# A change to a kernel

A Trainium2 kernel in Tile. Each change is traced through the code before it is run; then its result is given, and at the end why.

## The inputs

From the reference program:

~~~python
D_MODEL = 1024
BATCH = 1
SEQ = 256
DEPTH = 2
GRID_W = 64
CTX_LEN = 256
N_MIXERS = 3
N_MOD = 9
NORM_EPS = 1e-6
D_FF = 2816
FFT_GROUPS = 8
FFT_GROUP_W = D_MODEL // FFT_GROUPS
RET_HEADS = D_MODEL // 256
RET_DK = D_MODEL // RET_HEADS
RET_DV = 2 * RET_DK
RET_HK = RET_HEADS * RET_DK
RET_HV = RET_HEADS * RET_DV
RET_CHUNK = 128
ROPE_BASE = 10000.0
ROPE_FREQS = RET_DK // 4
S5_GROUP = 16
S5_GROUPS = D_MODEL // S5_GROUP
S5_STATE = 64
S5_DT_MIN = 0.001
S5_DT_MAX = 0.1
S5_C_STD = 0.5
N_FNET = (DEPTH + 2) // N_MIXERS
N_RET = (DEPTH + 1) // N_MIXERS
N_S5 = DEPTH // N_MIXERS
HEAD_DIM = 64
Q_BLOCK = 128
RWKV_HEADS = 8
RWKV_WIDTH = RWKV_HEADS * HEAD_DIM
RWKV_DECAY_RANK = 64
RWKV_ICLR_RANK = 64
RWKV_GATE_RANK = 128
RWKV_GN_EPS = 64e-5
NSA_Q_HEADS = 8
NSA_KV_GROUPS = 2
NSA_CMP_LEN = 32
NSA_CMP_STRIDE = 16
NSA_CMP_HIDDEN = 256
NSA_SEL_BLOCK = 64
NSA_SEL_TOPN = 16
NSA_WINDOW = 512
NSA_FORCE_SCORE = 1e9
SWA_Q_HEADS = 8
SWA_KV_HEADS = 2
SWA_WINDOW = 128
def setup_inputs(seed=0):
    out = dict(first_inputs(seed))
    for name, value in second_inputs(seed + 1).items():
        if name != "x":
            out[name + "_2"] = value
    return out
def setup_inputs(seed=0):
    import zlib
    import numpy as np
    out = dict(_drawn_inputs(seed))
    spreads = {}
    factors = {'norm_g': 2.728,
     'ln2_w_2': 3.001,
     'lnf_w_2': 2.851,
     'rwkv_k_k_2': 5.284,
     'rwkv_ln_w_2': 4.086,
     'rwkv_ln_b_2': 3.875,
     'nsa_pe_k_2': 6.996,
     'swa_sinks_2': 5.882}
    for name, (base, spread) in spreads.items():
        noise = np.random.default_rng([zlib.crc32(name.encode()), seed]).standard_normal(out[name].shape)
        drawn = base * np.exp(spread * noise) if base else spread * noise
        out[name] = jnp.asarray(drawn.astype(out[name].dtype))
    for name, factor in factors.items():
        out[name] = (out[name] * factor).astype(out[name].dtype)
    return out
~~~

## The kernel

This version passes the check below. Parts that the changes do not touch are left out, as marked.

~~~python
import math
from contextlib import ExitStack
import concourse.bass as bass
import concourse.tile as tile
from concourse import mybir
F32 = mybir.dt.float32
F32R = mybir.dt.float32r
I32 = mybir.dt.int32
U32 = mybir.dt.uint32
AF = mybir.ActivationFunctionType
ALU = mybir.AluOpType
AX = mybir.AxisListType
PSUM = bass.MemoryType.PSUM
DRAM = bass.MemoryType.DRAM
D = 1024
KC = 8
N = 256
EPS = 1e-6
def wtiles(w, cols):
    import numpy as np
    k, m = w.shape
    t = w.reshape(k // 128, 128, m // cols, cols).transpose(2, 1, 0, 3)
    return np.ascontiguousarray(t.reshape(m // cols, 128, k // 128 * cols))
def fmaj(v):
    import numpy as np
    t = np.asarray(v)
    t = t.reshape(t.shape[:-1] + (t.shape[-1] // 128, 128))
    return np.ascontiguousarray(np.moveaxis(t, -1, 0))
# ... lines 29 to 63 left out
    same = q[:, None] // 32 == q[None, :] // 32
# ... lines 65 to 81 left out
def layouts(a):
# ... lines 83 to 109 left out
    o["vecs"] = np.pad(v, ((0, 0), (0, 0), (0, 66 - v.shape[2])))
    o["low"] = np.concatenate([np.concatenate([a["rwkv_w2_2"], a["rwkv_a2_2"]], 1), a["rwkv_g2_2"]], 2)
    pe = np.stack([a["nsa_pe_k_2"], a["nsa_pe_v_2"]], 1)
    o["pe"] = pe.reshape(2, 2, 16, 128).transpose(0, 3, 1, 2)
# ... lines 114 to 121 left out
    o["wq"] = np.stack([wtiles(a["peer_wq_2"][i], 128) for i in range(2)])
    o["subk"] = a["peer_subkeys_2"].transpose(0, 4, 1, 2, 3).reshape(2, 128, 16, 128)
    o["ln2"] = a["ln2_w_2"].reshape(2, 8, 128).transpose(0, 2, 1)
    o["lnf"] = fmaj(a["lnf_w_2"])
    o["rel_bias"] = a["rel_bias_2"]
    for i in range(2):
# ... lines 128 to 130 left out
class Kern:
    def __init__(self, tc, I, out, tap=None, parts=3):
        self.parts = parts
        self.tc, self.nc, self.I, self.out = tc, tc.nc, I, out
        self._tap = tap
        self.n = 0
    def tap(self, name, ap):
        if self._tap is not None:
            self._tap(self, name, ap)
    def nm(self, s):
        self.n += 1
        return f"{s}_{self.n}"
    def t(self, pool, shape, tag, dt=F32, bufs=None):
        if bufs is None:
            return pool.tile(shape, dt, tag=tag, name=self.nm(tag))
        return pool.tile(shape, dt, tag=tag, name=self.nm(tag), bufs=bufs)
    def ps(self, tag="mm", shape=(128, 512)):
        bufs = self.banks[tag]
        return self.psum.tile(list(shape), F32, tag=tag, name=self.nm("ps" + tag), bufs=bufs)
    def load(self, pool, shape, tag, src, bufs=None, eng=None):
        x = self.t(pool, shape, tag, bufs=bufs)
        (eng or self.nc.sync).dma_start(out=x, in_=src)
        return x
    def split(self, src, hi, lo):
        self.nc.scalar.copy(out=hi, in_=src)
        self.nc.vector.tensor_tensor(out=lo, in0=src, in1=hi.bitcast(F32), op=ALU.subtract)
    def wsplit(self, src, cols, k=KC):
        raw = self.t(self.wp, [128, 2048], "wraw")
        self.nc.sync.dma_start(out=raw[:, : k * cols], in_=src)
        hi = self.t(self.wp, [128, 2048], "whi", F32R, bufs=2)
        lo = self.t(self.wp, [128, 2048], "wlo", F32R, bufs=2)
        self.split(raw[:, : k * cols], hi[:, : k * cols], lo[:, : k * cols])
        v = lambda x: x[:, : k * cols].rearrange("p (k c) -> p k c", k=k)
        return v(hi), v(lo)
    def mm3(self, out, wh, wl, xh, xl, first, last):
        mm = self.nc.tensor.matmul
        mm(out, lhsT=wh, rhs=xh, start=first, stop=False)
        mm(out, lhsT=wl, rhs=xh, start=False, stop=False)
        mm(out, lhsT=wh, rhs=xl, start=False, stop=last)
    def rinv(self, pool, h, nt, ones, nch, eps):
        nc = self.nc
        ps = self.ps("st")
        for c in range(nch):
            sq = self.t(pool, [128, 512], "sq", bufs=2)
            nc.scalar.activation(sq[:, :nt], h(c), AF.Square)
            nc.tensor.matmul(ps[:, :nt], lhsT=ones, rhs=sq[:, :nt], start=(c == 0), stop=(c == nch - 1))
        return self.rsqrt2(pool, ps[:, :nt], nt, eps)
    def rsqrt2(self, pool, v, nt, eps):
        nc = self.nc
        z = self.t(pool, [128, 512], "rz", bufs=1)
        w = self.t(pool, [128, 512], "rw", bufs=1)
        r = self.t(pool, [128, 512], "rr", bufs=1)
        nc.scalar.activation(z[:, :nt], v, AF.Abs_reciprocal_sqrt, bias=self.cst(eps))
        nc.vector.tensor_tensor(out=w[:, :nt], in0=z[:, :nt], in1=z[:, :nt], op=ALU.mult)
        nc.vector.scalar_tensor_tensor(out=w[:, :nt], in0=v, scalar=eps, in1=w[:, :nt], op0=ALU.add, op1=ALU.mult)
        nc.vector.scalar_tensor_tensor(out=r[:, :nt], in0=w[:, :nt], scalar=-3.0, in1=z[:, :nt], op0=ALU.add, op1=ALU.mult)
        return r[:, :nt]
    def cst(self, v):
        if v not in self.csts:
            x = self.cp.tile([128, 1], F32, tag=f"cst{len(self.csts)}", name=self.nm("cst"))
            self.nc.vector.memset(x, v)
            self.csts[v] = x
        return self.csts[v]
    def mods(self, l, i):
# ... lines 195 to 197 left out
        for s in need:
            ms.append(self.b1.tile([128, 8], F32, tag=f"m{l}_{i}_{s}", name=self.nm("m")))
        self.m[l, i] = ms
        def chunk(c):
            w = self.load(self.mp, [128, D], "wmod", self.I["w_modT"][l, i, c], bufs=3)
            for s in need:
                junk = self.t(self.mp, [128, D], "junk", bufs=1)
                nc.vector.scalar_tensor_tensor(out=junk, in0=w, scalar=1.0, in1=self.sc[s], op0=ALU.mult, op1=ALU.mult,
                                               accum_out=ms[s][:, c : c + 1])
            if c == 7:
                for s in need:
                    nc.vector.tensor_tensor(out=ms[s], in0=ms[s], in1=self.bmod[:, l, i, :], op=ALU.add)
                self.mod_done(l, i, need)
        return [lambda c=c: chunk(c) for c in range(8)]
    def mod_done(self, l, i, need):
        nc = self.nc
        for s in need:
            m = self.m[l, i][s]
            if i in (1, 4, 7):
                nc.vector.tensor_scalar(m, m, 1.0, -0.5, op0=ALU.add, op1=ALU.mult)
                nc.vector.tensor_tensor(out=m, in0=m, in1=self.ng[:, l, i // 3, :], op=ALU.mult)
            elif i in (2, 8):
                nc.vector.tensor_scalar(m, m, 0.5, None, op0=ALU.mult)
    def pump(self, n):
        for _ in range(n):
            if self.todo:
                self.todo.pop(0)()
# ... lines 225 to 238 left out
    def ffn(self, l, f, ns):
# ... lines 240 to 245 left out
        with tc.tile_pool(name=self.nm("ffn"), bufs=1) as fp:
            gh = self.t(fp, [128, 11, 512], "gh", F32R)
            gl = self.t(fp, [128, 11, 512], "gl", F32R)
            for half in range(2):
                for j in range(11):
                    wh, wl = self.wsplit(self.I["ffn_in"][2 * l + f, half * 11 + j], 256)
                    pa, pb = self.ps(), self.ps()
                    for c in range(KC):
                        for p, o in ((pa, 0), (pb, 128)):
                            self.mm3(p[:, :nt], wh[:, c, o : o + 128], wl[:, c, o : o + 128], xh[:, c, :nt], xl[:, c, :nt],
                                     c == 0, c == KC - 1)
                    sa = self.t(fp, [128, 512], "sa", bufs=2)
                    nc.scalar.activation(sa[:, :nt], pa[:, :nt], AF.Silu)
                    nc.vector.tensor_tensor(out=sa[:, :nt], in0=sa[:, :nt], in1=pb[:, :nt], op=ALU.mult)
                    self.split(sa[:, :nt], gh[:, j, :nt], gl[:, j, :nt])
# ... lines 261 to 268 left out
    def resid(self, p, gate, dc, ns):
        for s in range(ns):
            hs = self.h[:, dc, s * N : s * N + N]
            self.nc.vector.scalar_tensor_tensor(out=hs, in0=p[:, s * N : s * N + N], scalar=gate[s][:, dc : dc + 1], in1=hs,
                                                op0=ALU.mult, op1=ALU.add)
    def fourier(self, l):
        nc, tc = self.nc, self.tc
        xh, xl = self.xh, self.xl
        with tc.tile_pool(name="four", bufs=1) as fp:
            cw = self.load(fp, [128, 256], "cw", self.I["dft_w"])
            cn = self.load(fp, [128, 4, N], "cn", self.I["dft_n"].rearrange("p (a n) -> p a n", a=4))
            def group(k, u):
                pq = self.t(fp, [128, 4, 256], "pq", bufs=2)
                for half in range(2):
                    p = self.ps()
                    for j in range(2):
                        tt = 2 * half + j
                        nc.tensor.matmul(p[:, j * 256 : j * 256 + 256], lhsT=u[:, tt * 128 : tt * 128 + 128], rhs=cw,
                                         start=True, stop=True)
                    nc.scalar.copy(out=pq[:, 2 * half : 2 * half + 2, :], in_=p.rearrange("p (a n) -> p a n", a=2))
                f = self.ps()
# ... lines 290 to 329 left out
    def retention(self, l):
# ... lines 331 to 333 left out
        with tc.tile_pool(name="ret", bufs=1) as rp:
            lg = self.log_gamma(rp)
            rope = self.load(rp, [128, 4, N], "rope", self.I["rope"].rearrange("p (a n) -> p a n", a=4))
            dist = self.load(rp, [128, 4, 2, N], "dist", self.I["dist"].rearrange("p (a b n) -> p a b n", a=4, b=2))
            self.modnorm(l, 3, 2, lambda c, xn: self.split(xn, xh[:, c, :], xl[:, c, :]))
            def rotate(p, dst, par, scale):
                cs, sn = rope[:, 2 * par, :], rope[:, 2 * par + 1, :]
                a = self.t(rp, [128, N], "ra", bufs=2)
                b = self.t(rp, [128, N], "rb", bufs=2)
                stt(out=a, in0=p, scalar=scale, in1=cs, op0=ALU.mult, op1=ALU.mult)
                stt(out=b[0:64], in0=p[64:128], scalar=scale, in1=sn[64:128], op0=ALU.mult, op1=ALU.mult)
                stt(out=b[64:128], in0=p[0:64], scalar=scale, in1=sn[0:64], op0=ALU.mult, op1=ALU.mult)
                nc.gpsimd.tensor_tensor(out=dst, in0=a, in1=b, op=ALU.add)
            def project(hd):
                qT = self.t(rp, [128, 2, N], "qT", bufs=2)
                kT = self.t(rp, [128, 2, 512], "kT", bufs=2)
                V = self.t(rp, [128, 4, 512], "V", bufs=2)
                G = self.t(rp, [128, 4, N], "G", bufs=2)
# ... lines 352 to 384 left out
            def attend(hd, qT, kT, V, G):
                lf, lb = lg[:, hd : hd + 1], lg[:, 4 + hd : 5 + hd]
                M = self.t(rp, [128, 4, N], "M", bufs=2)
# ... lines 388 to 404 left out
                O = self.t(rp, [128, 4, N], "O", bufs=1)
# ... lines 406 to 425 left out
            def output(hd, oh, ol):
                for t in range(2):
                    wh, wl = self.wsplit(self.I["ret_out"][hd, t], 512, 4)
                    for o in range(4):
                        p = self.ps()
                        for c in range(4):
                            self.mm3(p[:, :N], wh[:, c, o * 128 : o * 128 + 128], wl[:, c, o * 128 : o * 128 + 128],
                                     oh[:, c, :], ol[:, c, :], c == 0, c == 3)
                        self.resid(p, self.m[l, 5], 4 * t + o, 1)
# ... lines 435 to 441 left out
    def block1(self):
        nc, tc, I = self.nc, self.tc, self.I
        self.k["ones_dv"] = self.load(self.b1, [128, 128], "ones_dv", I["ones_dv"])
        h = self.h = self.t(self.b1, [128, KC, 512], "h")
        nc.sync.dma_start(out=h[:, :, 0:N], in_=I["xT"])
        with tc.tile_pool(name="wp", bufs=3) as self.wp:
            mp = ExitStack()
            self.mp = mp.enter_context(tc.tile_pool(name="mp", bufs=1))
# ... lines 450 to 455 left out
            nc.sync.dma_start(out=h[:, :, N:], in_=I["ctxT"])
            self.bmod = self.load(self.b1, [128, 2, 9, 8], "bmod", I["b_mod"])
            self.ng = self.load(self.b1, [128, 2, 3, 8], "ng", I["norm_g"])
            self.xh = self.t(self.b1, [128, 8, 512], "xh", F32R)
            self.xl = self.t(self.b1, [128, 8, 512], "xl", F32R)
# ... lines 461 to 478 left out
            r = self.rinv(self.b1, lambda c: h[:, c, :N], N, self.k["ones_d"], KC, EPS)
            fg = self.load(self.b1, [128, 8], "fg", I["final_g"])
            nc.vector.tensor_scalar(fg, fg, -0.5, None, op0=ALU.mult)
        self.x = self.xs.enter_context(tc.tile_pool(name="xp", bufs=1, side="right")).tile([128, KC, N], F32, name="x_res")
# ... lines 483 to 486 left out
    def w2(self, src, cols, tag="w2"):
        x = self.t(self.p2, [128, 1024], tag, bufs=self.NW2 if tag == "w2" else 2)
        self.nc.sync.dma_start(out=x[:, :cols], in_=src)
        return x[:, :cols]
    def proj(self, src, a, n, rhs, tag="mm", wtag="w2"):
        out = []
        for g in range(0, n, 4):
            m = min(4, n - g)
            p = self.ps(tag)
            for q in range(m):
                w = self.w2(src[a + g + q], 1024, wtag).rearrange("p (k m) -> p k m", k=8)
                for c in range(KC):
                    self.nc.tensor.matmul(p[:, q * 128 : q * 128 + 128], lhsT=w[:, c], rhs=rhs[:, c, :], start=(c == 0), stop=(c == KC - 1))
            out.append((a + g, m, p.rearrange("p (c t) -> p c t", c=4)[:, :m, :]))
        return out
    def small(self, shape, tag, bufs=2):
        return self.t(self.p2, shape, tag, bufs=bufs)
    def rsq(self, v, eps, dst, z):
        nc = self.nc
        nc.scalar.activation(z, v, AF.Abs_reciprocal_sqrt, bias=self.cst(eps))
        nc.vector.tensor_tensor(out=dst, in0=z, in1=z, op=ALU.mult)
        nc.vector.scalar_tensor_tensor(out=dst, in0=v, scalar=eps, in1=dst, op0=ALU.add, op1=ALU.mult)
        nc.vector.scalar_tensor_tensor(out=dst, in0=dst, scalar=-3.0, in1=z, op0=ALU.add, op1=ALU.mult)
    def norm2(self, j, w, dst, tag="t4", ps="mm"):
        nc = self.nc
        X = self.x[:, :, j * 128 : j * 128 + 128]
        sq = self.t(self.p2, [128, 8, 128], tag, bufs=self.NT4 if tag == "t4" else 2)
        nc.scalar.activation(sq, X, AF.Square)
        ps = self.ps(ps)[:, :128]
        for c in range(KC):
            nc.tensor.matmul(ps, lhsT=self.k["ones_d"], rhs=sq[:, c, :], start=(c == 0), stop=(c == KC - 1))
        r = self.small([128, 128], "nr" + tag, 1)
        self.rsq(ps, EPS, r, self.small([128, 128], "nz" + tag, 1))
        for c in range(KC):
            nc.vector.scalar_tensor_tensor(out=dst[:, c, :], in0=X[:, c, :], scalar=w[:, c : c + 1], in1=r,
                                           op0=ALU.mult, op1=ALU.mult)
    def t4(self):
        x = self.t(self.p2, [128, 8, 128], "t4", bufs=self.NT4)
        return x[:, :4], x[:, 4:]
    def phase_a(self, l, j):
        nc, I = self.nc, self.I
# ... lines 528 to 530 left out
        mm = nc.tensor.matmul
        act = nc.scalar.activation
        if j == 0:
            self.layer_consts(l)
        L = self.lc
        uT = self.small([128, 8, 128], "uT", 1)
        self.norm2(j, L["ln1"], uT)
        self.tap(f"u{l}{j}", uT)
        RW = self.small([128, 14, 129], "RW", 1)
# ... lines 540 to 561 left out
        NQ = self.small([128, 4, 128], "NQ", 1)
# ... lines 563 to 569 left out
        SQ = self.small([128, 4, 128], "SQ", 1)
        nc.scalar.mul(SQ, p, 0.125)
        p = self.ps("mm")
# ... lines 573 to 576 left out
        V = self.small([128, 384], "V", 2)
        nc.vector.tensor_copy(V, p[:, :384])
        self.V = self.V + [V] if j else [V]
        GT = self.small([128, 8, 3], "GT", 1)
        act(GT, p[:, 384:408].rearrange("p (h b) -> p h b", h=8), AF.Sigmoid)
        OA = self.rwkv(l, j, RW)
        self.tap(f"oa{l}{j}", OA)
        OB, OC = NQ, SQ
# ... lines 585 to 587 left out
        MG = self.small([128, 8, 128], "MG", 1)
        GA = self.small([128, 8, 128], "GA", 1)
        for a, m, p in self.proj(I["w_f"][l], 27, 8, uT):
            act(GA[:, a - 27 : a - 23], p, AF.Sigmoid)
        for b, o in ((2, OC), (1, OB), (0, OA)):
            for q in range(2):
                if b:
                    sg = self.small([128, 4, 128], "sg", 1)
                    ((_, _, p),) = self.proj(I["w_f"][l], 27 + 8 * b + 4 * q, 4, uT)
                    act(sg, p, AF.Sigmoid)
                else:
                    sg = GA[:, 4 * q : 4 * q + 4]
                p = self.ps("mm")
                for d in range(4):
# ... lines 602 to 605 left out
                p = p.rearrange("p (d t) -> p d t", d=4)
                mg = MG[:, 4 * q : 4 * q + 4]
                if b == 2:
                    tt(out=mg, in0=sg, in1=p, op=ALU.mult)
                else:
                    tt(out=sg, in0=sg, in1=p, op=ALU.mult)
                    tt(out=mg, in0=mg, in1=sg, op=ALU.add)
        for a, m, p in self.proj(I["w_out"][l], 0, 8, MG):
            X = self.x[:, a : a + m, js]
            tt(out=X, in0=X, in1=p, op=ALU.add)
        self.tap(f"xa{l}{j}", self.x[:, :, js])
    def layer_consts(self, l):
        nc, I = self.nc, self.I
        v = self.load(self.p2, [128, 66], "lc", I["vecs"][l], bufs=2)
        off, d = 0, {}
        for name, n in (("ln1", 8), ("mu", 14), ("w0", 4), ("a0", 4), ("k_k", 4), ("k_a", 4), ("r_k", 4), ("ln_w", 4), ("ln_b", 4)):
            d[name] = v[:, off : off + n]
            off += n
        nc.vector.tensor_scalar(d["ln1"], d["ln1"], -0.5, None, op0=ALU.mult)
        nc.vector.tensor_scalar(d["ln_w"], d["ln_w"], -0.5, None, op0=ALU.mult)
        d["pe"] = self.load(self.p2, [128, 2, 16], "pe", I["pe"][l], bufs=1)
        d["cw2"] = self.load(self.p2, [128, 2, 2, 64], "cw2", I["cw2"][l], bufs=1)
        sk = self.small([128, 8], "sink", 1)
        nc.sync.dma_start(out=sk, in_=I["sinks"][l : l + 1, :].broadcast_to([128, 8]))
        d["sink"] = sk
        self.lc = d
    def rwkv(self, l, j, RW):
        nc, I, L = self.nc, self.I, self.lc
        tt, stt, ts = nc.vector.tensor_tensor, nc.vector.scalar_tensor_tensor, nc.vector.tensor_scalar
        mm = nc.tensor.matmul
        act = nc.scalar.activation
        B4 = [128, 4, 128]
        bc = lambda v: v[:, :, None].to_broadcast(B4)
        k = self.k
        d0, d1 = self.t4()
        d2, d3 = self.t4()
        for (a, m), d in zip(((12, 2), (4, 4), (0, 4), (8, 4)), (d0, d1, d2, d3)):
            tt(out=d[:, :m], in0=RW[:, a : a + m, 0:128], in1=RW[:, a : a + m, 1:129], op=ALU.subtract)
            for i in range(m):
                z = RW[:, a + i, 1:129]
                stt(out=z, in0=d[:, i], scalar=L["mu"][:, a + i : a + i + 1], in1=z, op0=ALU.mult, op1=ALU.add)
        r, kz, v = RW[:, 0:4, 1:129], RW[:, 4:8, 1:129], RW[:, 8:12, 1:129]
        wa, zg = RW[:, 12, 1:129], RW[:, 13, 1:129]
        th = self.small([128, 128], "th", 1)
        act(th[0:64], wa[0:64], AF.Tanh)
        act(th[64:128], wa[64:128], AF.Copy)
        sgz = self.small([128, 128], "sgz", 1)
        act(sgz, zg, AF.Sigmoid)
        low = self.w2(I["low"][l], 1024)
        pw, pa, pg = self.ps("mm"), self.ps("ch"), self.ps("mm")
        for f in range(4):
            fs = slice(f * 128, f * 128 + 128)
            mm(pw[:, fs], lhsT=low[0:64, fs], rhs=th[0:64], start=True, stop=True)
            mm(pa[:, fs], lhsT=low[64:128, fs], rhs=th[64:128], start=True, stop=True)
            mm(pg[:, fs], lhsT=low[:, 512 + f * 128 : 640 + f * 128], rhs=sgz, start=True, stop=True)
        lw, a = self.t4()
        for f in range(4):
            fs = slice(f * 128, f * 128 + 128)
            act(lw[:, f], pw[:, fs], AF.Sigmoid, bias=L["w0"][:, f : f + 1])
            act(a[:, f], pa[:, fs], AF.Sigmoid, bias=L["a0"][:, f : f + 1])
        g = self.small(B4, "rg", 1)
        nc.scalar.copy(out=g, in_=pg.rearrange("p (f t) -> p f t", f=4))
        cw, en = self.t4()
        for f in range(4):
            nc.vector.tensor_tensor_scan(cw[:, f], k["reset"], lw[:, f], 0.0, op0=ALU.mult, op1=ALU.add)
        tt(out=lw, in0=cw, in1=lw, op=ALU.subtract)
        EH = math.exp(-0.5)
        act(lw, lw, AF.Exp, scale=-EH)
        act(en, cw, AF.Exp, scale=EH)
        act(cw, cw, AF.Exp, scale=-EH)
        WC = self.small([128, 4, 4], "WC", 1)
        nc.vector.tensor_copy(WC, cw[:, :, 31::32])
        kk, sq = self.t4()
        tt(out=kk, in0=kz, in1=bc(L["k_k"]), op=ALU.mult)
        act(sq, kk, AF.Square)
        p = self.ps("mm")
        mm(p, lhsT=k["blk1"], rhs=sq.rearrange("p f t -> p (f t)"), start=True, stop=True)
        sm = sq.rearrange("p f t -> p (f t)")
        ts(sm, p, 1e-12, None, op0=ALU.max)
        rk, t = self.t4()
        rk = rk.rearrange("p f t -> p (f t)")
        self.rsq(sm, 0.0, rk, t.rearrange("p f t -> p (f t)"))
        stt(out=kk.rearrange("p f t -> p (f t)"), in0=rk, scalar=-0.5, in1=kk.rearrange("p f t -> p (f t)"), op0=ALU.mult, op1=ALU.mult)
        stt(out=t, in0=a, scalar=-1.0, in1=bc(L["k_a"]), op0=ALU.add, op1=ALU.mult)
        stt(out=kz, in0=t, scalar=1.0, in1=kz, op0=ALU.add, op1=ALU.mult)
        AR = self.small([128, 4, 2, 128], "AR", 1)
        tt(out=AR[:, :, 0, :], in0=lw, in1=kk, op=ALU.mult)
        tt(out=AR[:, :, 1, :], in0=cw, in1=r, op=ALU.mult)
        be, ka = self.small(B4, "be", 1), self.small(B4, "ka", 1)
        tt(out=a, in0=a, in1=kk, op=ALU.mult)
        tt(out=be, in0=a, in1=en, op=ALU.mult)
        tt(out=ka, in0=kz, in1=en, op=ALU.mult)
        Ld = self.small([128, 8, 32], "Ld", 1)
        for half in range(2):
            p = self.ps("mm").rearrange("p (h s) -> p h s", h=4)
            rs = slice(64 * half, 64 * half + 64)
            for f in range(4):
                mm(p[:, f], lhsT=AR[rs, f, 0, :], rhs=be[rs, f, :], start=True, stop=True)
            for c in range(4):
                cs = slice(32 * c, 32 * c + 32)
                tt(out=Ld[cs, half::2, :], in0=p[cs, :, cs], in1=k["low32"][cs, None, :].to_broadcast([32, 4, 32]),
                   op=ALU.mult)
        LP = self.t(self.p2, [128, 32, 32], "t4", bufs=self.NT4)
        src = Ld.rearrange("p h s -> p s h")[:, :, :, None].to_broadcast([128, 32, 8, 4])
        nc.vector.transpose(LP.rearrange("p a b -> p (a b)"), src)
        nc.vector.memset(LP.rearrange("p a b -> p (a b)")[:, 0::33], 1.0)
        TP = self.small([128, 32, 8], "TP", 1)
        nc.vector.tensor_copy(TP, k["negi"])
        for q in range(31, -1, -1):
            w = 32 - q
            tmp = self.small([128, 8, 32], "tmp", 2)
            tt(out=tmp[:, :, :w], in0=TP[:, q:, :].rearrange("p s t -> p t s"),
               in1=LP[:, q, q:][:, None, :].to_broadcast([128, 8, w]), op=ALU.mult)
            nc.vector.tensor_reduce(out=TP[:, q, :], in_=tmp[:, :, :w], axis=AX.X, op=ALU.add, negate=True)
        TQ = self.small([128, 8, 32], "TQ", 1)
        nc.vector.transpose(TQ.rearrange("p a b -> p (a b)"), TP.rearrange("p s t -> p t s"))
        TT = self.TT
        for c in range(4):
            cs = slice(32 * c, 32 * c + 32)
            nc.vector.tensor_copy(TT[cs, :, cs].rearrange("p h (u t) -> p h u t", u=4),
                                  TQ[cs].rearrange("p t (h u) -> p h u t", h=8))
        tm = []
        for i, s in enumerate((lambda f: AR[:, f, 0, :], lambda f: be[:, f, :], lambda f: ka[:, f, :], lambda f: v[:, f, :])):
            p = self.ps("mm")
            for f in range(4):
                nc.tensor.transpose(p[:, f * 128 : f * 128 + 128], s(f), k["ident"])
            x = self.small([128, 512], f"tm{i}", 1)
            nc.scalar.copy(out=x, in_=p)
            tm.append(x)
        At, Bt, Kt, Vt = tm
        LK = [self.t(self.p2, [128, 4, 2, 128], "t4", bufs=self.NT4) for _ in range(2)]
        for hf in range(2):
            rs = slice(64 * hf, 64 * hf + 64)
            for q in range(2):
                p = self.ps("mm")
                for i in range(2):
                    f = 2 * q + i
                    mm(p[:, i * 256 : i * 256 + 256], lhsT=ka[rs, f, :], rhs=AR[rs, f].rearrange("p b t -> p (b t)"), start=True, stop=True)
                tt(out=LK[hf][:, 2 * q : 2 * q + 2].rearrange("p h b t -> p h (b t)"), in0=p.rearrange("p (h t) -> p h t", h=2),
                   in1=k["up2"][:, None, :].to_broadcast([128, 2, 256]), op=ALU.mult)
        LB = self.t(self.p2, [128, 2, 4, 128], "t4", bufs=self.NT4)
        for hf in range(2):
            rs = slice(64 * hf, 64 * hf + 64)
            p = self.ps("mm")
            for f in range(4):
                mm(p[:, f * 128 : f * 128 + 128], lhsT=be[rs, f, :], rhs=AR[rs, f, 1, :], start=True, stop=True)
            tt(out=LB[:, hf], in0=p.rearrange("p (h t) -> p h t", h=4), in1=k["up2"][:, None, 128:].to_broadcast(B4), op=ALU.mult)
        p = self.ps("mm")
        for hd in range(8):
            mm(p[64 * (hd % 2) : 64 * (hd % 2) + 64, hd // 2 * 128 : hd // 2 * 128 + 128], lhsT=At[:, hd * 64 : hd * 64 + 64],
               rhs=TT[:, hd, :], start=True, stop=True)
        TA = self.small(B4, "TA", 1)
        nc.scalar.copy(out=TA, in_=p.rearrange("p (f t) -> p f t", f=4))
        p = self.ps("mm")
        for hd in range(8):
            mm(p[:, hd * 64 : hd * 64 + 64], lhsT=LK[hd % 2][:, hd // 2, 0, :], rhs=Vt[:, hd * 64 : hd * 64 + 64], start=True, stop=True)
        G = self.small([128, 512], "tm0", 1)
        nc.scalar.copy(out=G, in_=p)
        p = self.ps("mm")
        for hd in range(8):
            mm(p[:, hd * 64 : hd * 64 + 64], lhsT=TT[:, hd, :], rhs=G[:, hd * 64 : hd * 64 + 64], start=True, stop=True)
        TG = self.small([128, 512], "TG", 1)
        nc.scalar.mul(TG, p, -1.0)
        if j == 0:
            S = self.small(B4, "S", 2)
            nc.gpsimd.memset(S, 0.0)
        else:
            S = self.S
        SA = TG
        Y = self.small(B4, "Y", 1)
        for c in range(4):
            cs = slice(32 * c, 32 * c + 32)
            py = self.ps("ch")
            for f in range(4):
                mm(py[:, f * 32 : f * 32 + 32], lhsT=S[:, f, :], rhs=AR[:, f, 1, cs], start=True, stop=True)
            nc.scalar.copy(out=Y[:, :, cs], in_=py[:, :128].rearrange("p (f t) -> p f t", f=4))
            p1 = self.ps("ch")
            for f in range(4):
                mm(p1[cs, f * 128 : f * 128 + 128], lhsT=TA[:, f, cs], rhs=S[:, f, :], start=True, stop=True, tile_position=(0, 32 * c))
            stt(out=SA[cs], in0=p1[cs], scalar=-1.0, in1=TG[cs], op0=ALU.mult, op1=ALU.add)
            p2 = self.ps("ch")
            for f in range(4):
                fs = slice(f * 128, f * 128 + 128)
                mm(p2[:, fs], lhsT=Kt[cs, fs], rhs=Vt[cs, fs], start=True, stop=False, tile_position=(32 * c, 0))
                mm(p2[:, fs], lhsT=Bt[cs, fs], rhs=SA[cs, fs], start=False, stop=True, tile_position=(32 * c, 0))
            S2 = self.small(B4, "S", 2)
            tt(out=S2, in0=S, in1=p2.rearrange("p (f t) -> p f t", f=4), op=ALU.add)
            for f in range(4):
                stt(out=S2[:, f], in0=S2[:, f], scalar=WC[:, f, c : c + 1], in1=k["blk1"], op0=ALU.mult, op1=ALU.mult)
            S = S2
        self.S = S
        p = self.ps("mm")
        for hd in range(8):
            o = p[64 * (hd % 2) : 64 * (hd % 2) + 64, hd // 2 * 128 : hd // 2 * 128 + 128]
            mm(o, lhsT=Vt[:, hd * 64 : hd * 64 + 64], rhs=LK[hd % 2][:, hd // 2, 1, :], start=True, stop=False)
            mm(o, lhsT=SA[:, hd * 64 : hd * 64 + 64], rhs=LB[:, hd % 2, hd // 2, :], start=False, stop=True)
        tt(out=Y, in0=Y, in1=p.rearrange("p (f t) -> p f t", f=4), op=ALU.add)
        fl = lambda x: x.rearrange("p f t -> p (f t)")
        p = self.ps("mm")
        mm(p, lhsT=k["blk64"], rhs=fl(Y), start=True, stop=True)
        tt(out=fl(Y), in0=fl(Y), in1=p, op=ALU.subtract)
        sq, rr = self.t4()
        act(sq, Y, AF.Square)
        p = self.ps("mm")
        mm(p, lhsT=k["blk64"], rhs=fl(sq), start=True, stop=True)
        self.rsq(p, 64e-5, fl(rr), fl(sq))
        tt(out=Y, in0=Y, in1=rr, op=ALU.mult)
# ... lines 813 to 817 left out
        p = self.ps("mm")
        mm(p, lhsT=k["blk1"], rhs=fl(t), start=True, stop=True)
        t = t1
        tt(out=t, in0=v, in1=p.rearrange("p (f t) -> p f t", f=4), op=ALU.mult)
# ... lines 822 to 824 left out
    def nsa(self, l, j, NQ, SQ, GT, OB, OC):
        nc, I, L = self.nc, self.I, self.lc
        tt, stt, ts = nc.vector.tensor_tensor, nc.vector.scalar_tensor_tensor, nc.vector.tensor_scalar
        mm = nc.tensor.matmul
        act = nc.scalar.activation
        k = self.k
        kt = 128 * (j + 1)
# ... lines 832 to 834 left out
        for kv in range(2):
            LZ = self.small([128, 256], "LZ", 1)[:, : 32 * nb].rearrange("p (i g b) -> p i g b", i=16, g=2)
# ... lines 837 to 848 left out
            hid = self.small([16, 256], "hid", 1)
            act(hid[: 2 * nb], p[: 2 * nb, :256], AF.Gelu)
            p = self.ps("na")
            for c in range(2):
# ... lines 853 to 863 left out
        VC = self.small([16, 2, 64], "VC", 1)
# ... lines 865 to 869 left out
        PC = self.small([128, 8, 16], "PC", 1)
        pc = PC[:, :, :nbt]
        sh = [128, 8, nbt]
        for hf in range(2):
            rs = slice(64 * hf, 64 * hf + 64)
            p = self.ps("na")
            for f in range(4):
                mm(p[:, f * 16 : f * 16 + nbt], lhsT=NQ[rs, f, :], rhs=KC2[rs, f // 2, :nbt], start=True, stop=True)
            tt(out=pc[:, hf::2], in0=p[:, :64].rearrange("p (h b) -> p h b", h=4)[:, :, :nbt],
               in1=k["cmpm"][:, j, None, :nbt].to_broadcast([128, 4, nbt]), op=ALU.add)
# ... lines 880 to 882 left out
        tt(out=pc, in0=pc, in1=mx[:, :, None].to_broadcast(sh), op=ALU.subtract)
        act(pc, pc, AF.Exp)
        nc.vector.tensor_reduce(out=sm, in_=pc, axis=AX.X, op=ALU.add)
        ts(sm, sm, 1e-30, None, op0=ALU.max)
# ... lines 887 to 889 left out
        def cmp_t(half):
            x = self.small([16, 4, 128], "PCT", 1)
            p = self.ps("na")
            for q in range(4):
                nc.tensor.transpose(p[:nbt, q * 128 : q * 128 + 128], PC[:, 4 * half + q, :nbt], k["ident"])
            nc.scalar.copy(out=x[:nbt], in_=p[:nbt].rearrange("p (h t) -> p h t", h=4))
            return x
        def biases(q):
            x = self.small([128, 4, 256], "tb", 1)
            nc.sync.dma_start(out=x, in_=self.bias[q].rearrange("h t s -> t h s"))
            return x
        def softmax_pair(S, bias, extra):
            P = self.small([128, 2, N], "P", 2)
            st = self.small([128, 2], "mxp", 2)
            tt(out=P[:, :, :kt], in0=S, in1=bias, op=ALU.add)
            if extra is None:
                nc.vector.tensor_reduce(out=st, in_=P[:, :, :kt], axis=AX.X, op=ALU.max, negate=True)
            else:
                nc.vector.tensor_reduce(out=st, in_=P[:, :, :kt], axis=AX.X, op=ALU.max)
# ... lines 909 to 911 left out
            for b in range(2):
                act(P[:, b, :kt], P[:, b, :kt], AF.Exp, bias=st[:, b : b + 1], accum_out=su[:, b : b + 1])
            if extra is not None:
                tt(out=st, in0=st, in1=extra, op=ALU.add)
                act(st, st, AF.Exp)
                tt(out=su, in0=su, in1=st, op=ALU.add)
            else:
# ... lines 919 to 921 left out
        def transposed(P, su):
            p = self.ps("na").rearrange("p (b c t) -> p b c t", b=2, c=2)
            for b in range(2):
                dg = self.small([128, 128], "dg", 2)
                nc.scalar.activation(dg, k["ident"], AF.Copy, scale=su[:, b : b + 1])
                for c in range(nk):
                    mm(p[:, b, c, :], lhsT=P[:, b, c * 128 : c * 128 + 128], rhs=dg, start=True, stop=True)
            PT = self.small([128, 2, 2, 128], "PT", 2)
            nc.vector.tensor_copy(PT[:, :, :nk], p[:, :, :nk])
            return PT
        for hd in range(8):
# ... lines 933 to 936 left out
            s = self.ps("na")[:, : 2 * kt].rearrange("p (b t) -> p b t", b=2)
            mm(s, lhsT=NQ[rs, f, :], rhs=self.KD[rs, g, 0:2, :kt], start=True, stop=True)
            if hd % 4 == 0:
                tb, PCT = biases(hd // 4), cmp_t(hd // 4)
            P, su = softmax_pair(s, tb[:, hd % 4, None, N - kt :].to_broadcast([128, 2, kt]), None)
            tt(out=su, in0=su, in1=GT[:, hd, 1:3], op=ALU.mult)
            PT = transposed(P, su)
            o = po[rs, :128]
            for b in range(2):
                for c in range(nk):
                    mm(o, lhsT=self.V[c][:, b * 128 + g * 64 : b * 128 + g * 64 + 64], rhs=PT[:, b, c, :], start=(b == 0 and c == 0), stop=False)
            mm(o, lhsT=VC[:nbt, g, :], rhs=PCT[:nbt, hd % 4, :], start=False, stop=True)
            if hf:
                nc.scalar.copy(out=OB[:, f, :], in_=po[:, :128])
        for g in range(2):
            tb = biases(2 + g)
            po = self.ps("ch")
            for hf in range(2):
                rs = slice(64 * hf, 64 * hf + 64)
                s = self.ps("na")[:, : 2 * kt].rearrange("p (b t) -> p b t", b=2)
                for i in range(2):
                    mm(s[:, i, :], lhsT=SQ[rs, 2 * g + i, :], rhs=self.KD[rs, g, 2, :kt], start=True, stop=True)
                P, su = softmax_pair(s, tb[:, hf::2, N - kt :], L["sink"][:, 4 * g + hf : 4 * g + 4 : 2])
                PT = transposed(P, su)
                for i in range(2):
                    o = po[rs, i * 128 : i * 128 + 128]
                    for c in range(nk):
                        mm(o, lhsT=self.V[c][:, 256 + g * 64 : 256 + g * 64 + 64], rhs=PT[:, i, c, :], start=(c == 0), stop=(c == nk - 1))
            nc.scalar.copy(out=OC[:, 2 * g : 2 * g + 2, :], in_=po[:, :256].rearrange("p (f t) -> p f t", f=2))
    def phase_p(self, l, j):
        nc, I = self.nc, self.I
        js = slice(j * 128, j * 128 + 128)
        tt, stt, ts = nc.vector.tensor_tensor, nc.vector.scalar_tensor_tensor, nc.vector.tensor_scalar
        mm = nc.tensor.matmul
        act = nc.scalar.activation
        k = self.k
        ln2 = self.load(self.p2, [128, 8], "ln2", I["ln2"][l], bufs=2)
        ts(ln2, ln2, -0.5, None, op0=ALU.mult)
        zT = self.small([128, 8, 128], "zT", 2)
        self.norm2(j, ln2, zT, "z", "pp")
        z = self.small([128, D], "z", 2)
        for half in range(2):
            p = self.ps("pp")
            for c in range(4):
                nc.tensor.transpose(p[:, c * 128 : c * 128 + 128], zT[:, 4 * half + c, :], k["ident"])
            nc.scalar.copy(out=z[:, half * 512 : half * 512 + 512], in_=p)
        route = {}
        def routes(hp):
            ((_, _, p),) = self.proj(I["wq"][l], 4 * hp, 4, zT, "pp", "wq")
            Q = self.small([128, 4, 128], "Q", 1)
            nc.scalar.copy(out=Q, in_=p)
            SK = self.load(self.p2, [128, 4, 128], "SK", I["subk"][l, :, 4 * hp : 4 * hp + 4], bufs=2)
            p = self.ps("pp")
            for i in range(4):
                mm(p[:, i * 128 : i * 128 + 128], lhsT=Q[:, i, :], rhs=SK[:, i, :], start=True, stop=True)
            S = self.small([128, 4, 128], "Ssc", 1)
            nc.scalar.copy(out=S, in_=p.rearrange("p (i n) -> p i n", i=4))
            tv = self.small([128, 4, 16], "tv", 1)
            ti = self.small([128, 4, 16], "ti", 1)
            tu = self.t(self.p2, [128, 4, 16], "tu", U32, bufs=1)
            for i in range(4):
                self.top16(S[:, i, :], tv[:, i, :], tu[:, i, :])
            nc.vector.tensor_copy(ti, tu)
            for q in range(2):
                cand = self.small([128, 16, 16], "cand", 1)
                tt(out=cand, in0=tv[:, 2 * q, :, None].to_broadcast([128, 16, 16]), in1=tv[:, 2 * q + 1, None, :].to_broadcast([128, 16, 16]),
                   op=ALU.add)
                sc = self.small([128, 16], "sc", 2)
                fu = self.t(self.p2, [128, 16], "fu", U32, bufs=1)
                self.top16(cand.rearrange("p a b -> p (a b)"), sc, fu)
                ij = self.t(self.p2, [128, 2, 16], "ij", U32, bufs=1)
                ts(ij[:, 0, :], fu, 4, None, op0=ALU.logical_shift_right)
                ts(ij[:, 1, :], fu, 15, None, op0=ALU.bitwise_and)
                ijf = self.small([128, 2, 16], "ijf", 1)
                nc.vector.tensor_copy(ijf, ij)
                ii = self.small([128, 2, 16], "ii", 1)
                s3 = [128, 16, 16]
                for w in range(2):
                    oh = self.small(s3, "oh", 1)
                    tt(out=oh, in0=ijf[:, w, :, None].to_broadcast(s3), in1=k["iota16"][:, None, :].to_broadcast(s3), op=ALU.is_equal)
                    tt(out=oh, in0=oh, in1=ti[:, 2 * q + w, None, :].to_broadcast(s3), op=ALU.mult)
                    nc.vector.tensor_reduce(out=ii[:, w, :], in_=oh, axis=AX.X, op=ALU.add)
                ex = self.t(self.p2, [128, 16], "ex", I32, bufs=5)
                stt(out=ex, in0=ii[:, 0, :], scalar=128.0, in1=ii[:, 1, :], op0=ALU.mult, op1=ALU.add)
                ga = self.small([128, 16], "ga", 5)
                nm = self.small([128, 2], "nm", 2)
                ts(nm[:, 0:1], sc[:, 0:1], -1.0, None, op0=ALU.mult)
                act(ga, sc, AF.Exp, bias=nm[:, 0:1], accum_out=nm[:, 1:2])
                nc.vector.reciprocal(nm[:, 1:2], nm[:, 1:2])
                ts(ga, ga, nm[:, 1:2], None, op0=ALU.mult)
                route[2 * hp + q] = (ex, ga)
        def gather(tag, tab, ex, s):
            x = self.t(self.p2, [128, D], tag, bufs=self.NU if tag == "ug" else self.NV)
            nc.gpsimd.indirect_dma_start(out=x, out_offset=None, in_=I[tab],
                                         in_offset=bass.IndirectOffsetOnAxis(ap=ex[:, s : s + 1], axis=0))
            return x
        routes(0)
        def rest(ahead):
            py = [self.ps("py"), self.ps("py")]
            acc = None
            for hd in range(8):
                ex, ga = route.pop(hd)
                hv = self.small([128, 16], "hv", 2)
                for s in range(16):
                    u = gather("ug", f"peer_u{l}", ex, s)
                    stt(out=u, in0=u, scalar=1.0, in1=z, op0=ALU.mult, op1=ALU.mult, accum_out=hv[:, s : s + 1])
                act(hv, hv, AF.Gelu)
                tt(out=hv, in0=hv, in1=ga, op=ALU.mult)
                if hd % 2 == 0 and hd < 6:
                    routes(hd // 2 + 1)
                if hd == 5:
                    ahead()
                for s in range(16):
                    v = gather("vg", f"peer_v{l}", ex, s)
                    if s % 3 == 1:
                        if acc is None:
                            acc = self.small([128, D], "acc", 1)
                            ts(acc, v, hv[:, s : s + 1], None, op0=ALU.mult)
                        else:
                            stt(out=acc, in0=v, scalar=hv[:, s : s + 1], in1=acc, op0=ALU.mult, op1=ALU.add)
                        continue
                    dg = self.small([128, 128], "dgp", 2)
                    act(dg, k["ident"], AF.Copy, scale=hv[:, s : s + 1])
                    for half in range(2):
                        mm(py[half], lhsT=dg, rhs=v[:, half * 512 : half * 512 + 512], start=(hd == 0 and s == 0), stop=(hd == 7 and s == 15))
            y = acc
            for half in range(2):
                hs = slice(half * 512, half * 512 + 512)
                tt(out=y[:, hs], in0=y[:, hs], in1=py[half], op=ALU.add)
            for half in range(2):
                p = self.ps("py")
                for c in range(4):
                    nc.tensor.transpose(p[:, c * 128 : c * 128 + 128], y[:, (4 * half + c) * 128 : (4 * half + c) * 128 + 128], k["ident"])
                X = self.x[:, 4 * half : 4 * half + 4, js]
                tt(out=X, in0=X, in1=p.rearrange("p (c t) -> p c t", c=4), op=ALU.add)
            self.tap(f"xp{l}{j}", self.x[:, :, js])
        return rest
    def top16(self, v, out, idx):
        nc = self.nc
        nc.vector.max(out=out[:, 0:8], in_=v)
        nc.vector.max_index(out=idx[:, 0:8], in_max=out[:, 0:8], in_values=v)
        nc.vector.match_replace(out=v, in_to_replace=out[:, 0:8], in_values=v, imm_value=-3.0e38)
        nc.vector.max(out=out[:, 8:16], in_=v)
        nc.vector.max_index(out=idx[:, 8:16], in_max=out[:, 8:16], in_values=v)
    def final(self, j):
        nc = self.nc
        lnf = self.load(self.p2, [128, 8], "ln2", self.I["lnf"], bufs=2)
        nc.vector.tensor_scalar(lnf, lnf, -0.5, None, op0=ALU.mult)
        f = self.small([128, 8, 128], "zT", 2)
        self.norm2(j, lnf, f, "z", "pp")
        z = self.small([128, D], "z", 2)
        for half in range(2):
            p = self.ps("pp")
            for c in range(4):
                nc.tensor.transpose(p[:, c * 128 : c * 128 + 128], f[:, 4 * half + c, :], self.k["ident"])
            nc.scalar.copy(out=z[:, half * 512 : half * 512 + 512], in_=p)
        nc.sync.dma_start(out=self.out[0, j * 128 : j * 128 + 128, :], in_=z)
    NW2, NT4, NU, NV = 4, 4, 3, 3
    def block2(self):
        nc, tc, I = self.nc, self.tc, self.I
        with ExitStack() as es:
            dr = es.enter_context(tc.tile_pool(name="dr", bufs=1, space=DRAM))
            lines = dr.tile([16, 384], F32, name="lines")
            self.bias = dr.tile([4, 4, 128, N], F32, name="bias")
            with tc.tile_pool(name="rel", bufs=1) as rp:
                rb = self.load(rp, [32, 16], "rb", I["rel_bias"])
                oh = self.load(rp, [32, 384], "relhot", I["relhot"])
                rm = self.load(rp, [16, 384], "relmask", I["relmask"])
                p = self.ps("mm")
                nc.tensor.matmul(p[:16, :384], lhsT=rb, rhs=oh, start=True, stop=True)
                nc.vector.tensor_tensor(out=rm, in0=rm, in1=p[:16, :384], op=ALU.add)
                nc.sync.dma_start(out=lines, in_=rm)
                diag = bass.AP(lines.tensor, lines.offset + 127, [[384, 16], [-1, 128], [1, N]])
                nc.sync.dma_start(out=self.bias.rearrange("q h t s -> (q h) t s"), in_=diag)
            self.p2 = es.enter_context(tc.tile_pool(name="p2", bufs=1))
            for nme, w in (("blk1", 128), ("blk64", 128), ("low32", 32), ("up2", 256), ("reset", 128), ("iota16", 16)):
                self.k[nme] = self.load(self.p2, [128, w], nme, I[nme])
            self.k["negi"] = self.load(self.p2, [128, 32, 8], "negi", I["negi"])
            self.k["cmpm"] = self.load(self.p2, [128, 2, 16], "cmpm", I["cmpm"])
            self.TT = self.t(self.p2, [128, 8, 128], "TT")
            nc.gpsimd.memset(self.TT, 0.0)
            steps = [(0, 0), (0, 1), (1, 0), (1, 1)]
            steps = [(0, 0), (0, 1), (1, 0), (1, 1)]
            self.phase_a(0, 0)
            rest = self.phase_p(0, 0)
            for i, (l, j) in enumerate(steps):
                box = []
                if i < 3:
                    self.phase_a(*steps[i + 1])
                    rest(lambda: box.append(self.phase_p(*steps[i + 1])))
                else:
                    rest(lambda: None)
                if l == 1:
                    self.final(j)
                rest = box.pop() if box else None
    def run(self):
        nc, tc, I = self.nc, self.tc, self.I
        with ExitStack() as es:
            self.xs = es.enter_context(ExitStack())
            self.cp = es.enter_context(tc.tile_pool(name="cp", bufs=1))
            self.csts, self.m, self.k = {}, {}, {}
            for nme in ("ones_d", "ident"):
                self.k[nme] = self.load(self.cp, [128, 128], nme, I[nme])
            for v in (EPS, 64e-5, 0.0):
                self.cst(v)
            if self.parts & 1:
                self.banks = {"mm": 6, "st": 2}
                with tc.tile_pool(name="b1", bufs=1) as self.b1, tc.tile_pool(name="ps1", bufs=1, space=PSUM) as self.psum:
                    self.block1()
            else:
                self.x = self.t(self.cp, [128, KC, N], "x")
                nc.sync.dma_start(out=self.x, in_=I["x1T"])
            self.banks = {"mm": 2, "ch": 1, "na": 2, "pp": 1, "py": 2}
            if self.parts & 2:
                with tc.tile_pool(name="ps2", bufs=1, space=PSUM) as self.psum:
                    self.block2()
_OUTS = [((1, N, D), "float32")]
def kernel(**inputs):
# ... lines 1155 to 1161 left out
    arrays, I = {}, {}
    for name, a in arr.items():
        arrays[f"in_{name}_dram"] = a
        I[name] = nc.dram_tensor(f"in_{name}_dram", a.shape, _mybir.dt.from_np(a.dtype), kind="ExternalInput").ap()
    out = nc.dram_tensor("out_0_dram", _OUTS[0][0], F32, kind="ExternalOutput").ap()
# ... lines 1167 to 1171 left out
~~~

## The check

Each version is built for the chip and then run in the instruction-level simulator with its race detector on. The run must end, and the outputs must be finite and agree with the reference within bounds. A version can fail by a data race, a semaphore race, a deadlock, NaN or inf, wrong values, a read of memory that it has not written, or a refusal by the build. The simulator fills memory that was never written with NaN and refuses most reads of bytes that still belong to an earlier tile. Tile gives a tile its slot at its first write; tiles of one tag take their slots in the order in which the code first writes them, while other ready work may be reordered; a deadlock over slots is found when the kernel is built.

## Change 1, to the kernel above

~~~diff
--- before.py
+++ after.py
@@ -646,18 +646,15 @@
                 stt(out=z, in0=d[:, i], scalar=L["mu"][:, a + i : a + i + 1], in1=z, op0=ALU.mult, op1=ALU.add)
         r, kz, v = RW[:, 0:4, 1:129], RW[:, 4:8, 1:129], RW[:, 8:12, 1:129]
         wa, zg = RW[:, 12, 1:129], RW[:, 13, 1:129]
-        th = self.small([128, 128], "th", 1)
-        act(th[0:64], wa[0:64], AF.Tanh)
-        act(th[64:128], wa[64:128], AF.Copy)
-        sgz = self.small([128, 128], "sgz", 1)
-        act(sgz, zg, AF.Sigmoid)
+        act(wa[0:64], wa[0:64], AF.Tanh)
+        act(zg, zg, AF.Sigmoid)
         low = self.w2(I["low"][l], 1024)
         pw, pa, pg = self.ps("mm"), self.ps("ch"), self.ps("mm")
         for f in range(4):
             fs = slice(f * 128, f * 128 + 128)
-            mm(pw[:, fs], lhsT=low[0:64, fs], rhs=th[0:64], start=True, stop=True)
-            mm(pa[:, fs], lhsT=low[64:128, fs], rhs=th[64:128], start=True, stop=True)
-            mm(pg[:, fs], lhsT=low[:, 512 + f * 128 : 640 + f * 128], rhs=sgz, start=True, stop=True)
+            mm(pw[:, fs], lhsT=low[0:64, fs], rhs=wa[0:64], start=True, stop=True)
+            mm(pa[:, fs], lhsT=low[64:128, fs], rhs=wa[64:128], start=True, stop=True)
+            mm(pg[:, fs], lhsT=low[:, 512 + f * 128 : 640 + f * 128], rhs=zg, start=True, stop=True)
         lw, a = self.t4()
         for f in range(4):
             fs = slice(f * 128, f * 128 + 128)
@@ -713,7 +710,7 @@
         nc.vector.tensor_copy(TP, k["negi"])
         for q in range(31, -1, -1):
             w = 32 - q
-            tmp = self.small([128, 8, 32], "tmp", 2)
+            tmp = self.small([128, 8, 32], "tmp", 1)
             tt(out=tmp[:, :, :w], in0=TP[:, q:, :].rearrange("p s t -> p t s"),
                in1=LP[:, q, q:][:, None, :].to_broadcast([128, 8, w]), op=ALU.mult)
             nc.vector.tensor_reduce(out=TP[:, q, :], in_=tmp[:, :, :w], axis=AX.X, op=ALU.add, negate=True)
@@ -972,7 +969,7 @@
         k = self.k
         ln2 = self.load(self.p2, [128, 8], "ln2", I["ln2"][l], bufs=2)
         ts(ln2, ln2, -0.5, None, op0=ALU.mult)
-        zT = self.small([128, 8, 128], "zT", 2)
+        zT = self.small([128, 8, 128], "zT", 1)
         self.norm2(j, ln2, zT, "z", "pp")
         z = self.small([128, D], "z", 2)
         for half in range(2):
@@ -985,7 +982,7 @@
             ((_, _, p),) = self.proj(I["wq"][l], 4 * hp, 4, zT, "pp", "wq")
             Q = self.small([128, 4, 128], "Q", 1)
             nc.scalar.copy(out=Q, in_=p)
-            SK = self.load(self.p2, [128, 4, 128], "SK", I["subk"][l, :, 4 * hp : 4 * hp + 4], bufs=2)
+            SK = self.load(self.p2, [128, 4, 128], "SK", I["subk"][l, :, 4 * hp : 4 * hp + 4], bufs=1)
             p = self.ps("pp")
             for i in range(4):
                 mm(p[:, i * 128 : i * 128 + 128], lhsT=Q[:, i, :], rhs=SK[:, i, :], start=True, stop=True)
@@ -1082,7 +1079,7 @@
         nc = self.nc
         lnf = self.load(self.p2, [128, 8], "ln2", self.I["lnf"], bufs=2)
         nc.vector.tensor_scalar(lnf, lnf, -0.5, None, op0=ALU.mult)
-        f = self.small([128, 8, 128], "zT", 2)
+        f = self.small([128, 8, 128], "zT", 1)
         self.norm2(j, lnf, f, "z", "pp")
         z = self.small([128, D], "z", 2)
         for half in range(2):
@@ -1091,7 +1088,7 @@
                 nc.tensor.transpose(p[:, c * 128 : c * 128 + 128], f[:, 4 * half + c, :], self.k["ident"])
             nc.scalar.copy(out=z[:, half * 512 : half * 512 + 512], in_=p)
         nc.sync.dma_start(out=self.out[0, j * 128 : j * 128 + 128, :], in_=z)
-    NW2, NT4, NU, NV = 4, 4, 3, 3
+    NW2, NT4, NU, NV = 4, 4, 4, 4
     def block2(self):
         nc, tc, I = self.nc, self.tc, self.I
         with ExitStack() as es:
~~~

### Trace

1. The hunks, in order.
- Hunk 1 (`rwkv`): tags "th" and "sgz" go. Tanh runs in place on `RW[0:64, 12, 1:129]`, Sigmoid in place on `RW[:, 13, 1:129]`. The matmuls into `pw`, `pa`, `pg` ("mm", "ch", "mm") read `wa` and `zg` directly.
- Hunk 2: tag "tmp", [128, 8, 32], bufs 2 to 1.
- Hunk 3: tag "zT" in `phase_p`, [128, 8, 128], bufs 2 to 1.
- Hunk 4: tag "SK", [128, 4, 128], bufs 2 to 1.
- Hunk 5: tile `f` in `final`, tag "zT", bufs 2 to 1.
- Hunk 6: `NU`, `NV` 3 to 4: tags "ug" and "vg", [128, 1024] fp32.

2. Hunk 1, values. The `stt(out=z, in0=d[:, i], ...)` of pair `(12, 2)` writes `RW[:, 12, 1:129]` and `RW[:, 13, 1:129]` before the activations read them. The old `th[64:128]` was a plain Copy of `wa[64:128]`, so `rhs=wa[64:128]` carries the same numbers. Tanh touches partitions 0..63 only and leaves that half alone.

3. Hunk 1, legality. The new moving operands are fp32 SBUF slices with 128 contiguous elements, starting one element (4 bytes) into a 129-wide row. The Trainium skill, "SBUF — State Buffer", asks for a start at a multiple of the element size, which holds. Start partitions match: `low[0:64]` with `wa[0:64]`, `low[64:128]` with `wa[64:128]`. `pw` and `pa` come from different row tiles and remain separate PSUM tiles. The removed Copy took a VectorE-to-ScalarE-to-TensorE chain with it; the `pa` matmul now depends on the `stt` write of RW directly, a read-after-write on one tile that Tile tracks.

4. Does a later reader need the raw chunks 12 and 13? The printed part of `rwkv` afterwards uses `r`, `kz`, `v` only. The carry into column 0 of the next RW lies in `phase_a` lines 540 to 561, left out. The existing `stt` already overwrites columns 1:129 with mixed values, so a carry of raw values cannot be taken after this point.

5. Hunk 2. Trip q=31: `tt` writes `tmp[:, :, :1]`, `tensor_reduce` reads it and writes `TP[:, 31, :]`. Trip q=30 writes a new `tmp[:, :, :2]`, after the reduce released the slot; it needs `TP[:, 31]` from that reduce anyway. Trips q=16 (w=16) and q=0 (w=32) go alike, each read covering exactly the written `:w`. One slot suffices.

6. Hunk 4. `SK` is loaded, read by four matmuls in the same `routes` call, then dead. The next load, in `routes(hp+1)`, waits on those matmuls, which need only `Q`, `SK` and a "pp" bank, all from earlier code.

7. Hunks 3 and 5: who holds the single "zT" slot? Program order from `block2`:
- `phase_a(0,0)`, `phase_p(0,0)`: writes zT00, `routes(0)`.
- i=0: `phase_a(0,1)`, rest00. `routes(hd // 2 + 1)` at hd=0, 2, 4 reads zT00 through `self.proj(..., zT, "pp", "wq")`. At hd=5 `ahead()` runs `phase_p(0,1)`, which writes zT01. The last reader, `routes(3)` at hd=4, precedes it, so this handover is clean.
- i=1: `phase_a(1,0)`, rest01, `ahead()` writes zT10 after zT01's `routes(3)`. `l == 0`, no `final`.
- i=2, (l, j) = (1, 0): `phase_a(1,1)`, rest10, `ahead()` at hd=5 writes zT11 and runs its `routes(0)`. Then `if l == 1: self.final(j)` runs `final(0)`, which takes `f` = "zT", call it f0.
- i=3: rest11 calls `routes(1)`, `routes(2)`, `routes(3)` at hd=0, 2, 4, all reading zT11. Then `final(1)`.

So f0 is asked for while zT11 still has readers later in the code. With two slots f0 took the slot of zT10. With one, f0's first write (the `stt` on `dst[:, 0, :]` in `norm2`) waits until the `routes(3)` matmuls of rest11.

8. Does that wait alone close a cycle? Other ready work may be reordered, so rest11 could run ahead of `final(0)` unless it needs a slot or an order that `final(0)` holds. The shared tags are "pp", "z" (tag of both `sq` and `z`, 2 slots), "nrz", "nzz", "ln2".

9. Tag "pp", `self.banks` gives `"pp": 1`. First writes in code order:
- A: `norm2` statistics in `final(0)`, `ps = self.ps(ps)[:, :128]`. Its readers are in `rsq`, which writes "nrz" and "nzz", not f0. A is released.
- B, C: `p = self.ps("pp")` for half 0 and 1 in `final(0)`, first written by `nc.tensor.transpose(p[:, 0:128], f[:, 4 * half + c, :], ...)`.
- D: the `p` of `proj` in rest11's `routes(1)`, first written by `matmul(p[:, 0:128], lhsT=w[:, 0], rhs=rhs[:, 0, :])` with `rhs` = zT11.

Tiles of one tag are first written in code order, so D follows B and C.

10. The cycle. B's first transpose reads `f[:, 0, :]`, so it needs f0 written. f0 needs the "zT" slot. The slot frees only when zT11's last reader ends, and D's matmuls are among those readers. D's first write comes after B's. B waits on f0, f0 on zT11's release, the release on D, D on B. No printed line between `final(0)` and hd=0 of rest11 gives `routes(1)` another bank or another copy of zT. The cycle consists of data, slot and tag order only, so no schedule avoids it.

11. Tag "z" is unchanged in count, but a second knot is worth a check. At `final(0)` the tile z11 is live for rest11's `stt(out=u, ..., in1=z)`; z10 is dead after hd=7 of rest10. `sq` of `final(0)` takes the freed slot, its matmuls release it, then `z` of `final(0)` takes it. No further fault there.

12. Hunk 6, space per partition. Freed: "th" 512 B, "sgz" 512 B, "tmp" 1024 B, "SK" 2048 B, "zT" 4096 B, total 8192 B. Added: one slot each of "ug" and "vg", 2 × 4096 = 8192 B. The net is 0 B, so `p2` keeps its size. Each gathered tile is written whole by `indirect_dma_start` before its read, and extra slots only loosen waits.

13. Weighing. Hunks 1, 2, 4 and 6 close on printed lines, with the column-0 carry unseen but not able to matter before the build ends. Hunks 3 and 5 make f0 of `final(0)` wait on zT11, and the order of the "pp" tiles ties rest11's `routes(1)` behind `final(0)`'s transposes. That cycle is certain, and a deadlock over slots is found at build, ahead of any simulated access. The forecast is a deadlock reported while the kernel is built.

Verdict before the run: it deadlocks (chance of passing: 4 in 100).

### Result

The version deadlocked.

~~~text
DeadlockException: Deadlock detected!
Tile wq_4784_26655 (needed by I-26656, InstDMACopy from kernel.py::489) is waiting for a slot of tag 'wq' of pool 'p2' (bufs=2); all of that tag's slots are held by wq_4782_26635, wq_4783_26645.
Tile SK_4910_27208 (needed by I-27209, InstDMACopy from kernel.py::152) is waiting for a slot of tag 'SK' of pool 'p2' (bufs=1); all of that tag's slots are held by SK_4787_26677.
Tile zT_4754_26509 (needed by I-26527, InstTensorScalarPtr from kernel.py::521) is waiting for a slot of tag 'zT' of pool 'p2' (bufs=1); all of that tag's slots are held by zT_4594_25810.
If the tiles on a line above must be live at the same time, raise bufs= for their tag or give some of them another tag.
  line 1164, in kernel: with _tile.TileContext(nc) as tc:
~~~

## Trying a fix

Step 10 found it: `zT_4754` is f0 of `final(0)`, `zT_4594` is zT11, and `wq_4782`, `wq_4783`, `wq_4784` and `SK_4787` belong to rest11's `routes(1)`. `SK_4910`, of `routes(2)`, merely queues behind. Only hunk 5 is at fault; `f` needs a slot outside "zT".

~~~diff
--- before.py
+++ after.py
@@ -1080,5 +1080,5 @@
         lnf = self.load(self.p2, [128, 8], "ln2", self.I["lnf"], bufs=2)
         nc.vector.tensor_scalar(lnf, lnf, -0.5, None, op0=ALU.mult)
-        f = self.small([128, 8, 128], "zT", 1)
+        f = self.small([128, 8, 128], "uT", 1)
         self.norm2(j, lnf, f, "z", "pp")
         z = self.small([128, D], "z", 2)
~~~

Tag "uT" has one slot of the same shape. Both calls of `final` come after `phase_a(1,1)`, the last user of that slot, so f0 waits only on earlier code, and the second `f` on the first one's transposes. No bytes are added: 8192 freed still balance 8192 taken. Remaining risk lies in the single "SK" slot and the in-place activations, whose column-0 carry is likely taken earlier, before values are mixed. Chance of passing: 91 in 100.

The patched version passed the check.

The run confirms that moving `f` off "zT" ends the deadlock and that the rest passes the check; the patched version was not run on a chip. The patch cures the fault and gives up no hunk's saving, but the second `f` must await the first's transposes. "`f` needs a slot outside "zT"" is too strong: a second "zT" slot breaks that wait too, for 4096 bytes per partition. "Only hunk 5 is at fault" is too narrow: hunks 3 and 5 together take the shared tag to one slot.

## Why change 1 failed

The rule that decides the case is the check's: tiles of one tag are first written in code order. On tag "pp" that puts the `proj` tile of `routes(1)` behind the transposes of `final`, which read `f`. The message names the waits on "zT", "wq" and "SK"; the link through "pp" follows from the rule. Before the change, the second "zT" slot, freed by the `zT` of `phase_p(1, 0)`, took `f`, so those transposes did not wait on `routes(1)`.

On a chip. The build stops while the instructions are being ordered, so no program exists and nothing reaches a chip.

The trace in hindsight. Steps 7, 9 and 10 decided it. Step 8 lists too many shared tags: of its five, rest11 takes new tiles only of "pp", and it reads z11 of "z". Step 4 rested on the left-out carry lines of `phase_a`; the patched version keeps hunk 1 and passes, which settles that doubt for the check. It also keeps "tmp" and "SK" at one slot, "zT" at one slot in `phase_p`, and `NU`, `NV` at 4, in agreement with steps 5, 6 and 12.

To carry over. When a tag loses slots, list in code order each new tile of the tag and the last reader of the tile whose slot it must take. Where that reader comes later in the code, check whether it waits, through data, a slot or the order of a tag such as "pp", on the waiting tile or its consumers.
